# A change to a kernel

A Trainium2 kernel in raw Bass. Each change is traced through the code before it is run; then its result is given, and at the end why.

## The inputs

From the reference program:

~~~python
D_MODEL = 1024
BATCH = 1
SEQ = 256
DEPTH = 2
N_HEADS = 16
HEAD_DIM = D_MODEL // N_HEADS
N_KV_GROUPS = 4
HEADS_PER_GROUP = N_HEADS // N_KV_GROUPS
N_BRANCH = 3
CMP_LEN = 32
CMP_STRIDE = 16
CMP_HIDDEN = 4 * HEAD_DIM
SLC_LEN = 64
SLC_TOP_N = 16
WINDOW = 512
Q_BLOCK = 64
D_FF = 2816
CONV_WIDTH = 3
RMS_EPS = 1e-6
NEG_INF = -1e30
FORCE_SCORE = 1e30
CHUNK = 128
RET_HEADS = 4
RET_QK_DIM = 128
RET_V_DIM = 256
RET_QK_WIDTH = RET_HEADS * RET_QK_DIM
RET_V_WIDTH = RET_HEADS * RET_V_DIM
GMLP_GROUPS = 4
GMLP_WIDTH = D_MODEL
GMLP_GROUP_DIM = GMLP_WIDTH // GMLP_GROUPS
POOL_WINDOWS = (2, 4, 8, 16)
POOL_GROUPS = 4
POOL_WIDTH = D_MODEL
POOL_GROUP_DIM = POOL_WIDTH // POOL_GROUPS
BRANCH_WIDTH = D_MODEL
D_FF_2 = 4 * D_MODEL
N_MOD = 6
ROPE_BASE = 10000.0
EPS = 1e-6
SPLITS = (RET_QK_WIDTH, RET_QK_WIDTH, RET_V_WIDTH, RET_V_WIDTH,
          GMLP_WIDTH, GMLP_WIDTH, POOL_WIDTH, N_BRANCH * D_MODEL)
_drawn_inputs = setup_inputs
def setup_inputs(seed=0):
    out = dict(first_inputs(seed))
    for name, value in second_inputs(seed + 1).items():
        if name != "x":
            out[name + "_2"] = value
    return out
def setup_inputs(seed=0):
    import zlib
    import numpy as np
    out = dict(_drawn_inputs(seed))
    spreads = {}
    factors = {'ada_b': 2.719,
     'kv_norm_g': 2.944,
     'kv_ada_b': 8.0,
     'cmp_pos': 3.071,
     'b_ada_2': 3.435,
     'norm1_2': 8.0,
     'norm2_2': 6.572,
     'bs_gmlp_2': 4.803,
     'vnorm_gmlp_2': 26.484,
     'b_pool_2': 43.888,
     'pool_scale_2': 4.109,
     'final_norm_2': 7.955}
    for name, (base, spread) in spreads.items():
        noise = np.random.default_rng([zlib.crc32(name.encode()), seed]).standard_normal(out[name].shape)
        drawn = base * np.exp(spread * noise) if base else spread * noise
        out[name] = jnp.asarray(drawn.astype(out[name].dtype))
    for name, factor in factors.items():
        out[name] = (out[name] * factor).astype(out[name].dtype)
    return out
~~~

## The kernel

This version passes the check below. Parts that the changes do not touch are left out, as marked.

~~~python
from contextlib import ExitStack
import numpy as np
import concourse.bass as bass
from concourse import mybir
F32 = mybir.dt.float32
F32R = mybir.dt.float32r
I32 = mybir.dt.int32
ALU = mybir.AluOpType
ACT = mybir.ActivationFunctionType
AX = mybir.AxisListType
P = 128
D = 1024
T = 256
KT = D // P
DEPTH = 2
D_FF = 2816
FFN_STEPS = D_FF // 256
D_FF_2 = 4 * D
FF2_STEPS = D_FF_2 // 256
HEADS, DH, GROUPS = 16, 64, 4
R = HEADS // GROUPS
N_CMP = (T - 32) // 16 + 1
NEG = -1e30
EPS = 1e-6
RING = 4
SBUF_TOP = 229344 // 32 * 32
CHUNK = 2048
# ... lines 28 to 34 stand in the diff
CH = {}
for _name, _n in (("ffn00", 3 * FFN_STEPS), ("conv_in", 12), ("conv_out", 4), ("ffn01", 3 * FFN_STEPS),
                  ("kv", 6), ("cmp", 4), ("ffn10", 3 * FFN_STEPS), ("nsa_in", 5), ("nsa_out", 4),
                  ("ffn11", 3 * FFN_STEPS),
                  ("mix0", 48), ("mix0_out", 4), ("ff0", 2 * FF2_STEPS),
                  ("mix1", 48), ("mix1_out", 4), ("ff1", 2 * FF2_STEPS)):
    CH[_name] = _at
    _at += _n
N_CHUNKS = _at
FFN_SEQ = [("in", 0), ("in", 1), ("in", 2)] + [x_ for j in range(FFN_STEPS - 3) for x_ in (("out", j), ("in", j + 3))] + \
    [("out", j) for j in range(FFN_STEPS - 3, FFN_STEPS)]
FF2_SEQ = [("in", j) for j in range(5)] + [x_ for j in range(FF2_STEPS - 5) for x_ in (("out", j), ("in", j + 5))] + \
    [("out", j) for j in range(FF2_STEPS - 5, FF2_STEPS)]
HEAD = 4
FIRST_SEQ = [("head", 0), ("in", HEAD)] + \
    [x_ for j in range(FFN_STEPS - HEAD - 1) for x_ in (("out", j), ("in", j + HEAD + 1))] + \
    [("out", j) for j in range(FFN_STEPS - HEAD - 1, FFN_STEPS)]
FFN_AT, FF2_AT, FIRST_AT = {}, {}, {}
for _seq, _places, _in in ((FFN_SEQ, FFN_AT, 2), (FF2_SEQ, FF2_AT, 1), (FIRST_SEQ, FIRST_AT, 2)):
    _at = 0
    for _x in _seq:
        _places[_x] = _at
        _at += {"in": _in, "out": 1, "head": KT}[_x[0]]
FIRST_TILES = [t_ for k in range(KT) for t_ in (KT + k, k)]
HID0 = {}
_at = 0
for _name, _n in (("ffn00", FFN_STEPS), ("ffn01", FFN_STEPS), ("ffn10", FFN_STEPS), ("ffn11", FFN_STEPS),
                  ("ff0", FF2_STEPS), ("ff1", FF2_STEPS)):
    HID0[_name] = _at
    _at += _n
VEC = {}
_v = 0
for _name, _n in (("norm_g", 96), ("ada_b", 144), ("kv_norm_g", 8), ("kv_ada_b", 16), ("b_ada_2", 96),
                  ("norm1_2", 16), ("norm2_2", 16), ("a_conv", 24), ("vnorm", 16), ("b_pool", 16),
                  ("pool_scale", 16), ("final", 8)):
    VEC[_name] = _v
    _v += _n
N_VEC = _v
def slopes():
    return [2.0 ** (-8.0 * (h + 1) / HEADS) for h in range(HEADS)]
def tables():
    f = np.float32
    ident = np.eye(P, dtype=f)
    ones = np.full((P, P), 1.0 / D, f)
# ... lines 79 to 122 left out
def build(nc, I, out, at):
    seen = {}
    ctx = ExitStack()
    with ctx:
        def sb(name, shape, dt=F32):
            return ctx.enter_context(nc.sbuf_tensor(name, shape, dt))
        def sem(name):
            return ctx.enter_context(nc.semaphore(name))
# ... lines 131 to 143 left out
        tmp8 = nc.alloc_sbuf_tensor_at("tmp8", [P, KT, T], F32, offset=mix_at - 4 * KT * T)
# ... lines 145 to 161 left out
        accy = sb("accy", [P, 2, T])
# ... lines 163 to 170 left out
        PY = ctx.enter_context(nc.psum_tensor("PY", [P, 8, T], F32))
        PS = {"A": PA, "B": PB, "Y": PY}
# ... lines 173 to 198 left out
        steps = {"T": sem("tensor_step"), "S": sem("scalar_step"), "V": sem("vector_step"), "G": sem("gpsimd_step")}
        def need(eng, key, mark):
            eng.wait_ge(steps[key], at[key, mark])
# ... lines 202 to 208 left out
        def head_ps(j):
            return (PA[:], PB[:], PY[:, 0:4, :], PY[:, 4:8, :])[j]
# ... lines 211 to 220 left out
        def head_at(n_):
            b_ = 1 if n_ < 4 else n_ % 2
            return flat["B"][:, 512 * b_:512 * b_ + P]
# ... lines 224 to 285 left out
        def ffn_due(name, p):
            rn, a_ = RUN[name][1], 3 if name == "ffn10" else 5
            return min(rn, max(0, p - a_ + 1) * rn // (FFN_AT["in", FFN_STEPS - 1] - a_))
# ... lines 289 to 461 left out
        def _(pe):
            S = Steps(steps["T"], "T", seen)
# ... lines 464 to 470 left out
            def mm3(o_, c_slot, woff, X2, rhs, start, stop):
                xh, xl = X2
                w1, w2_ = whi[c_slot][:, woff:woff + P], wlo[c_slot][:, woff:woff + P]
                nc.tensor.matmul(o_, w1, rhs(xh), start=start, stop=False, skip_group_check=True)
                nc.tensor.matmul(o_, w1, rhs(xl), start=False, stop=False, skip_group_check=True)
                return nc.tensor.matmul(o_, w2_, rhs(xh), start=False, stop=stop, skip_group_check=True)
            def chunk(c, slot, ps, tile, kts, ms, op, k_first, k_last, before=None, tag=None):
                pe.wait_ge(lo_ready, c + 1)
                for kk, k in enumerate(kts):
                    if before:
                        before(k)
                    for m in range(ms):
                        last = mm3(ps[:, m, :], slot, tile(kk, m), (oph[op], opl[op]),
                                   lambda t_, k=k: t_[:, k, :], k == k_first and m % 2 == 0, k == k_last)
                        if tag and k == k_last and m in (1, 3, 5):
                            S(last, f"{tag}.bank{m // 2}")
                last.then_inc(multiplied, 1)
            def group512(c, buf, op, before=None):
                for h in range(2):
                    chunk(c + h, (c + h) % RING, PS[buf], tile_in512, range(4 * h, 4 * h + 4), 4, op, 0, 7, before)
            def zchunk(c, banks, tile, kts, sub, hook=None, half=False, at_=0, done=True):
                pe.wait_ge(lo_ready, c + 1)
                slot = c % RING
                for kk, k in enumerate(kts, at_):
                    if k == 0:
                        need(pe, "V", f"{sub}.wide")
                    need(pe, "S", f"{sub}.zhi{k}")
                    if hook and kk == 1:
                        hook()
                    for m, o_ in enumerate(banks):
                        w_ = slice(tile(kk, m), tile(kk, m) + P)
                        nc.tensor.matmul(o_[:, 0:ZC], whi[slot][:, w_], wide[:, k, :], start=k == 0, stop=False,
                                         skip_group_check=True)
                        nc.tensor.matmul(o_[:, 0:ZC], wlo[slot][:, w_], wide[:, k, :], start=False, stop=False,
                                         skip_group_check=True)
                    need(pe, "V", f"{sub}.zlo{k}")
                    for m, o_ in enumerate(banks):
                        w_ = slice(tile(kk, m), tile(kk, m) + P)
                        last = nc.tensor.matmul(o_[:, 0:T], whi[slot][:, w_], opl["A"][:, k, :], start=False, stop=k == KT - 1,
                                                skip_group_check=True)
                    if half and k == 3:
                        S(last, f"{sub}.zhalf")
                if done:
                    last.then_inc(multiplied, 1)
            def zgroup(c, bufs, tile, sub, hook=None):
                banks = zbanks(bufs)
                for h in range(2):
                    zchunk(c + h, banks, tile, range(4 * h, 4 * h + 4), sub, hook if h == 0 else None)
            def xnorm(sub):
                def products():
                    need(pe, "G", f"{sub}.acc")
                    for h in range(2):
                        last = nc.tensor.matmul(flat["A"][:, 512 * h + 260:512 * h + 260 + P], onesD, accx[:, P * h:P * h + P],
                                                start=True, stop=True, skip_group_check=True)
                    S(last, f"{sub}.ssq")
                return products
# ... lines 527 to 537 stand in the diff
                take("Y")
                for q in range(4):
                    if before:
                        before(2 * q)
                    out_rows(c + q, (2 * q, 2 * q + 1), op, 2 * q, q == 0, q == 3, tag if q == 3 else None)
            def idle(n):
                for _ in range(n):
                    nc.tensor.matmul(flat["A"][:, 0:P], ident, onesD, start=True, stop=True)
            def lo_of(tag):
                return lambda k: need(pe, "V", f"{tag}.lo{k}")
            def ffn(name, tag, z, op="A", between=None):
                c0 = CH[name]
                h0 = HID0[name]
                for kind, j in FFN_SEQ:
                    p_ = c0 + FFN_AT[kind, j]
                    if kind == "out":
                        pe.wait_ge(hid_lo, h0 + j + 1)
                        if j == 0:
                            take("Y")
                        out_rows(p_, (0, 1), "B", 2 * (j % 2), j == 0, j == FFN_STEPS - 1, tag if j == FFN_STEPS - 1 else None)
                    elif z and j < 2:
                        bufs = ("AB", "Y")[j]
                        for n_ in bufs:
                            take(n_)
                        zgroup(p_, bufs, tile_ffn_in, tag, xnorm(tag) if j == 1 else None)
                        for n_ in bufs:
                            by(n_, "V", f"{tag}.z{j}")
                    else:
                        buf = "AB"[j % 2]
                        take(buf)
                        for h in range(2):
                            chunk(p_ + h, (p_ + h) % RING, PS[buf], tile_ffn_in, range(4 * h, 4 * h + 4), 4, op, 0, 7,
                                  lo_of(tag) if j == (2 if z else 0) else None)
                            if between and j == 0:
                                between[h]()
                        freed[buf] = (hid_made, h0 + j + 1)
            def ff2(l, tag):
                c0 = CH[f"ff{l}"]
                h0 = HID0[f"ff{l}"]
                for kind, j in FF2_SEQ:
                    p_ = c0 + FF2_AT[kind, j]
                    if kind == "out":
                        pe.wait_ge(hid_lo, h0 + j + 1)
                        if j == 0:
                            take("Y")
                        out_rows(p_, (0, 1), "B", 2 * (j % 4), j == 0, j == FF2_STEPS - 1, tag if j == FF2_STEPS - 1 else None)
                    elif j < 4:
                        if j != 3:
                            take("ABY"[j])
                        zchunk(p_, zbanks("AB" if j < 2 else "Y")[2 * (j % 2):2 * (j % 2) + 2], tile_in256, range(8), tag,
                               xnorm(tag) if j == 1 else None, j == 3)
                        if j != 2:
                            by("ABYY"[j], "V", f"{tag}.z{j}")
                    else:
                        buf = "AB"[j % 2]
                        take(buf)
                        chunk(p_, p_ % RING, PS[buf], tile_in256, range(8), 2, "A", 0, 7, lo_of(tag) if j == 4 else None)
                        freed[buf] = (act_made, h0 + j + 1)
            def boundary(sub, nsub):
                take("A")
# ... lines 598 to 610 stand in the diff
                    nc.tensor.matmul(PB[:, 0, 0:P], onesD, sd[:, 0:P], start=True, stop=True, skip_group_check=True)
                    need(pe, "S", f"{sub}.diag")
                    S(nc.tensor.matmul(PB[:, 0, P:T], onesD, sd[:, P:T], start=False, stop=True, skip_group_check=True), f"{sub}.root")
                    by("B", "S", f"{sub}.rsty")
                    idle(GAP_X)
                elif nsub == "fin":
                    take("B")
                    need(pe, "V", "fin.acc")
                    for k in range(3, KT):
                        if k > 3:
                            need(pe, "S", f"fin.sq{k}")
                        sq = tmp8[:, k, :] if k > 3 else accx
                        for h in range(2):
                            last = nc.tensor.matmul(PB[:, 2, h:h + 1], sq[:, P * h:P * h + P], one, start=k == 3 and h == 0,
                                                    stop=k == KT - 1, skip_group_check=True)
                    S(last, "fin.ssq")
                    need(pe, "V", "fin.diag")
                    nc.tensor.matmul(PB[:, 0, 0:P], onesD, sd[:, 0:P], start=True, stop=True, skip_group_check=True)
                    need(pe, "S", "fin.diag")
                    S(nc.tensor.matmul(PB[:, 0, P:T], onesD, sd[:, P:T], start=False, stop=True, skip_group_check=True), "fin.root")
            def ffn_first():
                need(pe, "G", "unit")
                pe.wait_ge(crow_in, 16)
                for h in range(2):
                    last = nc.tensor.matmul(flat["A"][:, 512 * h:512 * h + 512], unit, crow1[:, 512 * h:512 * h + 512], start=True,
                                            stop=True)
                S(last, "crow")
                pe.wait_ge(base_in, 16)
                need(pe, "S", "csil0")
                idle(8)
                need(pe, "V", "in.acc")
                for h in range(2):
                    last = nc.tensor.matmul(PB[:, 2, h:h + 1], accx[:, P * h:P * h + P], one, start=h == 0, stop=True,
                                            skip_group_check=True)
                S(last, "in.xssq")
                idle(6)
                need(pe, "V", "in.diag")
                nc.tensor.matmul(PB[:, 0, 0:P], onesD, sd[:, 0:P], start=True, stop=True, skip_group_check=True)
                need(pe, "S", "in.diag")
                S(nc.tensor.matmul(PB[:, 0, P:T], onesD, sd[:, P:T], start=False, stop=True, skip_group_check=True), "in.root")
                for f in range(1, 4):
                    idle(9)
                    pe.wait_ge(ada_used, f)
                need(pe, "S", "in.rstd")
# ... lines 655 to 712 left out
            for kv in range(2):
                for h in range(2):
# ... lines 715 to 718 left out
                    for k in range(8):
                        kk = 8 * h + k
                        wh, wl = whi[slot][:, 256 * k:256 * k + 256], wlo[slot][:, 256 * k:256 * k + 256]
                        xh, xl = (e_[:, kv, kk:kk + 513:8] for e_ in (eh, el))
                        nc.tensor.matmul(o_, xh, wh, start=kk == 0, stop=False, skip_group_check=True)
                        nc.tensor.matmul(o_, xh, wl, start=False, stop=False, skip_group_check=True)
                        last = nc.tensor.matmul(o_, xl, wh, start=False, stop=kk == 15, skip_group_check=True)
# ... lines 726 to 761 left out
            for k in range(KT):
                wh_, wl_ = whi[(c + 2) % RING][:, k * 48:k * 48 + 48], wlo[(c + 2) % RING][:, k * 48:k * 48 + 48]
                for j in range(2):
                    o_ = flat["B"][0:48, 512 * j + 260:512 * j + 388 + 2 * j]
                    xh, xl = wide[:, k, P * j:P * j + P + 2 * j], opl["A"][:, k, P * j:P * j + P]
                    nc.tensor.matmul(o_, wh_, xh, start=k == 0, stop=False, skip_group_check=True)
                    nc.tensor.matmul(o_[:, 0:P], wh_, xl, start=False, stop=False, skip_group_check=True)
                    last = nc.tensor.matmul(o_, wl_, xh, start=False, stop=k == KT - 1, skip_group_check=True)
# ... lines 770 to 772 left out
            def scores(n_):
                ic, a, r = UNITS[n_]
                for b_, kk in enumerate((kslc, kwin)):
                    for u in range(2):
                        last = nc.tensor.matmul(score_at(n_, 2 * u + b_),
                                                qf[u * 64:u * 64 + 64, a * 4 + r, ic * P:ic * P + P],
                                                kk[u * 64:u * 64 + 64, a, 0:(ic + 1) * P], start=True, stop=True)
# ... lines 780 to 798 left out
            def weighted(n_):
# ... lines 800 to 806 left out
                for b_, br in enumerate(("slc", "win")):
                    for jc in range(ic + 1):
                        for u in range(2):
                            g = 2 * a + u
                            last = nc.tensor.matmul(oo[u * 64:u * 64 + 64], vtok[br][:, jc, g * 64:g * 64 + 64],
                                                    ptsb[n_ % 2][:, jc * 4 + 2 * u + b_, :], start=False,
                                                    stop=b_ == 1 and jc == ic, tile_position=(0, 64 * u))
# ... lines 814 to 817 left out
            def out_tiles(k, ms):
                for m in ms:
                    last = mm3(PY[:, m, :], (co + k // 2) % RING, tile_out(k % 2, m), (oph["B"], opl["B"]), lambda t_: t_[:, k, :],
# ... lines 821 to 857 left out
            for n_ in range(1, len(UNITS)):
# ... lines 859 to 864 left out
                elif n_ == 5:
                    need(pe, "S", "ptc0b")
                elif n_ == 9:
# ... lines 868 to 870 left out
                elif n_ > 5:
# ... lines 872 to 919 left out
            for l in range(2):
# ... lines 921 to 927 left out
                def tokens512(name, buf, before=None):
                    nonlocal c
                    take(buf)
                    for h in range(2):
                        slot = c % RING
                        pe.wait_ge(lo_ready, c + 1)
                        for kk in range(4):
                            k = 4 * h + kk
                            if before:
                                before(k)
                            wh, wl = whi[slot][:, 512 * kk:512 * kk + 512], wlo[slot][:, 512 * kk:512 * kk + 512]
                            for j in range(2):
                                o_ = flat[buf][:, 512 * j:512 * j + 512]
                                xh, xl = oph["A"][:, k, j * P:j * P + P], opl["A"][:, k, j * P:j * P + P]
                                nc.tensor.matmul(o_, xh, wh, start=k == 0, stop=False, skip_group_check=True)
                                nc.tensor.matmul(o_, xh, wl, start=False, stop=False, skip_group_check=True)
                                last = nc.tensor.matmul(o_, xl, wh, start=False, stop=k == KT - 1, skip_group_check=True)
# ... lines 945 to 957 left out
                for h in range(4):
                    nc.tensor.matmul(PY[:, 2 * h, :], X0[:, 4 + h, 0:P], X0[:, h, :], start=True, stop=True)
                    last = nc.tensor.matmul(PY[:, 2 * h + 1, 0:P], X0[:, 4 + h, P:2 * P], X0[:, h, P:2 * P],
# ... lines 961 to 968 left out
                for h in range(4):
                    for e in range(2):
                        t = 2 * h + e
                        nc.tensor.matmul(PY[:, t, :], vt[:, 0, t * P:t * P + P], sd_[:, h, 0:T], start=e == 0, stop=False,
                                         skip_group_check=True)
                        last = nc.tensor.matmul(PY[:, t, P:T], vt[:, 1, t * P:t * P + P], sd_[:, h, T:T + P], start=False,
                                                stop=True, skip_group_check=True)
# ... lines 976 to 981 left out
                for h in range(4):
                    last = nc.tensor.matmul(PA[:, h, :], onesD, t3(rr, 4)[:, h, :], start=h % 2 == 0, stop=True, skip_group_check=True)
# ... lines 984 to 995 left out
                for t in range(8):
                    for n_ in range(2):
                        last = nc.tensor.matmul(PY[:, t, n_ * P:n_ * P + P], vt[:, n_, t * P:t * P + P], wT[:, t // 2, :],
                                                start=t % 2 == 0 and n_ == 0, stop=True, skip_group_check=True)
# ... lines 1000 to 1009 left out
                for g in range(4):
                    for m in range(2):
                        for k in range(2):
                            last = nc.tensor.matmul(PY[:, 2 * g + m, :], wp[:, g, k, m * P:m * P + P],
                                                    t3(X[3], 8)[:, 2 * g + k, :], start=m == 0 and k == 0, stop=k == 1,
                                                    skip_group_check=True)
# ... lines 1016 to 1020 left out
                out1024(c, "A", f"b{l}0", lambda k, l=l: need(pe, "V", f"b{l}.mlo{k // 4}"))
                by("Y", "V", f"b{l}0.u7")
                boundary(f"b{l}0", f"b{l}1")
                ff2(l, f"b{l}1")
                by("Y", "V", f"b{l}1.u7")
                boundary("b01" if l == 0 else "b11", "b10" if l == 0 else "fin")
        @block.scalar
        def _(act):
            S = Steps(steps["S"], "S", seen)
            nxt = [0]
            AC = nc.scalar.activation
            def prep(c, w):
                slot = c % RING
                act.wait_ge(raw_ready[slot], 32 * (c // RING + 1))
                if c >= RING:
                    act.wait_ge(multiplied, c - (RING - 1))
                AC(whi[slot][:, 0:w], raw[slot][:, 0:w], ACT.Copy).then_inc(hi_ready, 1)
            def prep_to(c):
                while nxt[0] < min(c, N_CHUNKS):
                    prep(nxt[0], 384 if nxt[0] == CH["nsa_in"] + 2 else CHUNK)
                    nxt[0] += 1
            def prep_part(c, i):
                assert c == nxt[0]
                slot, w = c % RING, (384 if c == CH["nsa_in"] + 2 else CHUNK) // 4
                if i == 0:
                    act.wait_ge(raw_ready[slot], 32 * (c // RING + 1))
                    act.wait_ge(multiplied, c - (RING - 1))
                ins = AC(whi[slot][:, i * w:i * w + w], raw[slot][:, i * w:i * w + w], ACT.Copy)
                if i == 3:
                    ins.then_inc(hi_ready, 1)
                    nxt[0] += 1
            def load_table(func):
                act.wait_ge(steps["S"], S.n)
                S(AC(warm[:], epsc[:], func))
            def pre(sub, src, free=None, after=None):
                for k in range(KT):
                    if k == 4 and after:
                        prep_to(after)
                    need(act, "V", f"{sub}.t{k}")
                    if free:
                        free(k)
                    S(AC(oph["A"][:, k, :], src[:, k, :], ACT.Identity, bias=B_(sub)[:, k:k + 1]), f"{sub}.hi{k}")
            def boundary(sub, nsub, c_done, c_next):
                first = not sub.startswith("b")
# ... lines 1065 to 1076 stand in the diff
                    S(AC(tokn[:, 0:2], PB[:, 2, 0:2], ACT.Sqrt, bias=epsq[:], scale=1.0 / D ** 3), f"{sub}.ysd")
                    need(act, "V", f"{sub}.recip")
                    S(AC(sd[:, P:T], ident, ACT.Copy, scale=tokn[:, 3:4]), f"{sub}.diag")
                    need(act, "V", f"{sub}.u0")
                    S(AC(rsty[:], PB[:, 0, :], ACT.Copy), f"{sub}.rsty")
                for k in range(KT):
                    need(act, "V", f"{sub}.x{k}")
                    if nsub != "fin":
                        if not first:
                            act.wait_ge(multiplied, c_done - (1 if k < 6 else 0))
                        S(AC(oph["A"][:, k, :], x[:, k, :], ACT.Copy, scale=A_(nsub)[:, k:k + 1]), f"{nsub}.zhi{k}")
                    S(AC(tmp8[:, k, :], x[:, k, :], ACT.Square), f"{nsub}.sq{k}")
                    if first and k < 4:
                        prep_part(c_next + 2, k)
                prep_to(c_next + 3)
                if nsub == "fin":
                    for k in range(KT):
                        if k == 4:
                            need(act, "T", "fin.ssq")
                            S(AC(tokn[:, 0:2], PB[:, 2, 0:2], ACT.Sqrt, bias=epsq[:], scale=1.0 / D ** 3), "fin.ysd")
                            need(act, "V", "fin.recip")
                            S(AC(sd[:, P:T], ident, ACT.Copy, scale=tokn[:, 3:4]), "fin.diag")
                        S(AC(t10[:, k, :], x[:, k, :], ACT.Copy, scale=V("final", k, 1)), f"fin.g{k}")
            def xroot(nsub):
                need(act, "T", f"{nsub}.ssq")
                S(AC(sd[:].rearrange("p (h t) -> p h t", h=2), zspare, ACT.Sqrt, bias=epsc[:]), f"{nsub}.sd")
            def zcopy(name, dst, scale=None):
                need(act, "V", f"{name}.z")
                for m in range(4):
                    S(AC(dst[m], zt[:, m, :], ACT.Identity, bias=zb[:, m:m + 1], scale=1.0 if scale is None else scale[:, m:m + 1]), name)
            def ffn(name, tag, z):
                c0 = CH[name]
                h0 = HID0[name]
                if not z:
                    prep_to(c0 + 3)
                def high(j):
                    act.wait_ge(hid_made, h0 + j + 1)
                    if j >= 2:
                        act.wait_ge(multiplied, c0 + FFN_AT["out", j - 2] + 1)
                    b_ = 2 * (j % 2)
                    AC(oph["B"][:, b_:b_ + 2, :], hidf[:], ACT.Copy).then_inc(hid_hi, 1)
                for kind, j in FFN_SEQ:
                    p_ = c0 + FFN_AT[kind, j]
                    if kind == "out":
# ... lines 1121 to 1155 left out
            def ff2(l, tag):
                c0 = CH[f"ff{l}"]
                h0 = HID0[f"ff{l}"]
                def high(j):
# ... lines 1160 to 1162 left out
                    b_ = 2 * (j % 4)
                    AC(oph["B"][:, b_:b_ + 2, :], gact[:], ACT.Square).then_inc(hid_hi, 1)
                    act.wait_ge(hid_lo, h0 + j)
                    AC(hidf[:], gact[:], ACT.Square).then_inc(hid_made, 1)
                for kind, j in FF2_SEQ:
# ... lines 1168 to 1176 left out
                    elif j > 3:
# ... lines 1178 to 1194 left out
            def ffn_first():
# ... lines 1196 to 1199 left out
                for i in range(2):
                    act.wait_ge(x_in[i], 16)
                    S(AC(tmp8[:, 4 * i:4 * i + 4, :], x[:, 4 * i:4 * i + 4, :], ACT.Square), f"in.sq{i}")
# ... lines 1203 to 1224 left out
                def high(j):
# ... lines 1226 to 1228 left out
                    b_ = 2 * (j % 4)
                    AC(oph["B"][:, b_:b_ + 2, :], hidf[:], ACT.Copy).then_inc(hid_hi, 1)
# ... lines 1231 to 1388 left out
            for l in range(2):
# ... lines 1390 to 1420 left out
                for h in range(4):
                    S(AC(tmp8[:, 2 * h:2 * h + 2, :], PY[:, 2 * h:2 * h + 2, :], ACT.Square), q_ + f"osq{h}")
# ... lines 1423 to 1429 left out
                for j in range(2):
                    S(AC(vt[:, j, :], st[:, j, :], ACT.Square, accum_out=osd[:, j:j + 1]), q_ + "vsq")
# ... lines 1432 to 1466 left out
        def _(dve):
# ... lines 1468 to 1470 left out
            def own(v):
                dve.wait_ge(steps["V"], v)
            def settle():
                dve.wait_ge(steps["V"], S.n)
# ... lines 1475 to 1482 left out
            def ada_to(n):
                while ran[0] < n:
# ... lines 1485 to 1491 left out
                    nc.vector.tensor_tensor_reduce(slab[SL[g]], slab[SL[g]], crow[:], 1.0, 0.0, ALU.mult, ALU.add,
                                                   accum_out=fresh[:, col:col + 1]).then_inc(ada_used, 1)
                    ran[0] += 1
            def mods(name):
                g0, n = ADA0[name]
                dve.wait_ge(ada_used, g0 + n)
                for b in range(g0 // 8, (g0 + n) // 8):
                    m0, bias = BLOCKS[b]
                    v = S(TT(mod[:, m0:m0 + 8], fresh[:, 8 * (b % 8):8 * (b % 8) + 8], bias, ALU.add))
                own(v)
                for s_ in SCALES[name]:
                    sh = SUB[s_]["shift"]
                    v = S(STT(A_(s_), mod[:, sh + 8:sh + 16], 1.0, SUB[s_]["g_pre"], ALU.add, ALU.mult), f"{name}.mod")
                for s_ in GATES[name]:
                    sh = SUB[s_]["shift"]
                    if SUB[s_]["g_post"] is not None:
                        v = S(STT(G_(s_), mod[:, sh + 16:sh + 24], SUB[s_]["w"], SUB[s_]["g_post"], ALU.mult, ALU.mult),
                              f"{s_}.gate")
                    else:
                        v = S(TS(G_(s_), mod[:, sh + 16:sh + 24], 1.0, None, ALU.mult))
                own(v)
            def inverse(tag):
                need(dve, "S", f"{tag}.sd")
                settle()
                own(S(nc.vector.reciprocal(rstd[:], sd[:]), f"{tag}.r"))
            def pre(sub, src, after=None):
                def low(k):
                    need(dve, "S", f"{sub}.hi{k}")
                    S(STT(opl["A"][:, k, :], src[:, k, :], B_(sub)[:, k:k + 1], oph["A"][:, k, :].bitcast(F32),
                          ALU.add, ALU.subtract), f"{sub}.lo{k}")
                for k in range(KT):
                    S(STT(src[:, k, :], x[:, k, :], A_(sub)[:, k:k + 1], rstd[:], ALU.mult, ALU.mult), f"{sub}.t{k}")
                    if k > 0:
                        low(k - 1)
                    if k == 4 and after:
                        if callable(after):
                            after()
                        else:
                            prep_to(after)
                low(KT - 1)
            def zevac(name, bufs, rows=P, scale=None):
                for i, n_ in enumerate(bufs):
                    n = 4 if n_ == "Y" else 2
                    ps = flat[n_].rearrange("p (m e) -> p m e", e=512)
                    v = S(TT(zt[:, 2 * i:2 * i + n, :], ps[:, :, 0:T], rstd[:].unsqueeze(1).broadcast_to([P, n, T]), ALU.mult))
                    v = S(nc.vector.tensor_reduce(zb[:, 2 * i:2 * i + n], ps[:, :, T:ZC], AX.X, ALU.add), f"{name}.z")
                if scale:
                    own(v)
                    S(TS(zt[:], zt[:], scale, None, ALU.mult))
                    S(TS(zb[:], zb[:], scale, None, ALU.mult), f"{name}.z")
            def widened(nsub):
                own(S(nc.vector.tensor_copy(wide[:, :, T:T + 1], B_(nsub).unsqueeze(2))))
                S(TT(wide[:, :, T + 1:ZC], B_(nsub).unsqueeze(2), wide[:, :, T:T + 1].bitcast(F32), ALU.subtract), f"{nsub}.wide")
            def boundary(sub, nsub, c_done, c_next):
                first = not sub.startswith("b")
                if nsub != "fin":
                    widened(nsub)
                prep_to(c_next + (2 if first else 1))
                def low(k):
                    need(dve, "S", f"{nsub}.zhi{k}")
# ... lines 1552 to 1563 stand in the diff
                    def u(k):
                        if k == 0:
                            need(dve, "T", f"{sub}.root")
                            return S(TT(tmp8[:, 0, :], zt[:, 0, :], PB[:, 0, :], ALU.mult), f"{sub}.u0")
                        need(dve, "S", f"{sub}.rsty")
                        return S(STT(tmp8[:, k, :], PY[:, k, :], G_(sub)[:, k:k + 1], rsty[:], ALU.mult, ALU.mult), f"{sub}.u{k}")
                    def add(k, v):
                        own(v)
                        S(TT(x[:, k, :], x[:, k, :], tmp8[:, k, :], ALU.add), f"{sub}.x{k}")
                    add(0, u(0))
                    v = u(1)
                    low(0)
                    for k in range(1, KT):
                        add(k, v)
                        if k + 1 < KT:
                            v = u(k + 1)
                        if k > 1:
                            low(k - 1)
                    low(KT - 1)
                else:
                    for k in range(KT):
                        if k == 4:
                            prep_to(c_next + 2)
                        if k < KT - 2:
                            need(dve, "T", f"{sub}.y{k // 2}")
                        else:
                            dve.wait_ge(multiplied, c_done)
                        seen["V", f"{sub}.u{k}"] = S(STT(x[:, k, :], PY[:, k, :], G_(sub)[:, k:k + 1], x[:, k, :], ALU.mult, ALU.add),
                                                     f"{sub}.x{k}")
                        if nsub == "fin":
                            if 1 < k < 5:
                                need(dve, "S", f"fin.sq{k - 1}")
                                settle()
                                S(TT(accx[:], tmp8[:, 0, :] if k == 2 else accx[:], tmp8[:, k - 1, :], ALU.add), "fin.acc")
                        elif k > 0:
                            low(k - 1)
                    if nsub != "fin":
                        low(KT - 1)
                        prep_to(c_next + 2)
            def ffn(name, tag, z):
                c0 = CH[name]
                h0 = HID0[name]
                r0, rn = RUN[name]
                def some(p_):
                    ada_to(r0 + ffn_due(name, p_ - c0))
                def low(j):
                    dve.wait_ge(hid_hi, h0 + j + 1)
                    b_ = 2 * (j % 2)
                    TT(opl["B"][:, b_:b_ + 2, :], hidf[:], oph["B"][:, b_:b_ + 2, :].bitcast(F32), ALU.subtract).then_inc(hid_lo, 1)
                if not z:
                    prep_to(c0 + 3)
                for kind, j in FFN_SEQ:
                    p_ = c0 + FFN_AT[kind, j]
                    if kind == "out":
# ... lines 1618 to 1623 left out
                        elif j == FFN_STEPS - 3:
# ... lines 1625 to 1630 left out
                    if z and j < 2:
# ... lines 1632 to 1637 left out
                        else:
                            settle()
# ... lines 1640 to 1646 left out
                        for m in range(2):
                            i_ = STT(hidf[:, m, :], zt[:, 2 + m, :], zb[:, 2 + m:3 + m], gact[:, m, :], ALU.add, ALU.mult)
# ... lines 1649 to 1671 left out
            def angles():
# ... lines 1673 to 1682 left out
                own(S(TS(t1, t1, MAGIC, None, ALU.add)))
                own(S(TS(t1, t1, -MAGIC, None, ALU.add)))
                for cc in (C1, C2, C3):
                    own(S(STT(t0, t1, -cc, t0, ALU.mult, ALU.add)))
                own(S(TS(sin_, t0, 3.1415925, -3.1415925, ALU.min, ALU.max)))
                own(S(TS(t0, sin_, float(np.pi / 2), None, ALU.add)))
                own(S(TS(t1, t0, float(np.pi), -TWO_PI, ALU.is_gt, ALU.mult)))
                own(S(TT(t0, t0, t1, ALU.add)))
                own(S(TS(cos_, t0, 3.1415925, -3.1415925, ALU.min, ALU.max), "ang"))
            def ff2(l, tag):
# ... lines 1693 to 1697 left out
                def zev(j):
# ... lines 1699 to 1702 left out
                    b_ = 2 * (j % 2)
                    S(TT(zt[:, b_:b_ + 2, :], ps[:, :, 0:T], rstd[:].unsqueeze(1).broadcast_to([P, 2, T]), ALU.mult))
                    S(nc.vector.tensor_reduce(zb[:, b_:b_ + 2], ps[:, :, T:ZC], AX.X, ALU.add), f"{tag}.z{j}")
                def hid(j):
                    dve.wait_ge(hid_made, h0 + j + 1)
                    b_ = 2 * (j % 4)
                    TT(opl["B"][:, b_:b_ + 2, :], hidf[:], oph["B"][:, b_:b_ + 2, :].bitcast(F32), ALU.subtract).then_inc(hid_lo, 1)
# ... lines 1710 to 1723 left out
                for kind, j in FF2_SEQ[4:]:
                    p_ = c0 + FF2_AT[kind, j]
                    if kind == "out":
# ... lines 1727 to 1730 left out
                        elif j == FF2_STEPS - 2:
# ... lines 1732 to 1737 left out
            def ffn_first():
                need(dve, "S", "in.sq0")
                S(TT(accy[:], tmp8[:, 0:2, :], tmp8[:, 2:4, :], ALU.add))
                need(dve, "S", "in.sq1")
                v = S(TT(tmp8[:, 4:6, :], tmp8[:, 4:6, :], tmp8[:, 6:8, :], ALU.add))
                own(v)
                own(S(TT(accy[:], accy[:], tmp8[:, 4:6, :], ALU.add)))
                S(TT(accx[:], accy[:, 0, :], accy[:, 1, :], ALU.add), "in.acc")
                dve.wait_ge(vec_in, 16)
                S(STT(osd[:], V("ada_b", 8), 1.0, V("norm_g"), ALU.add, ALU.mult), "in.gb")
# ... lines 1748 to 1753 left out
                for k in range(KT):
                    slot = k % RING
                    for j in range(HEAD):
# ... lines 1757 to 1766 left out
                        if j == 0:
                            need(dve, "S", f"00.hi{k}")
                            S(STT(opl["A"][:, k, :], zt[:, k % 4, :], B_("00")[:, k:k + 1], oph["A"][:, k, :].bitcast(F32),
                                  ALU.add, ALU.subtract), f"00.lo{k}")
                    ada_to(min(16, 2 * k + 6))
                nxt[0] = KT
                def low(j):
                    dve.wait_ge(hid_hi, j + 1)
                    b_ = 2 * (j % 4)
                    TT(opl["B"][:, b_:b_ + 2, :], hidf[:], oph["B"][:, b_:b_ + 2, :].bitcast(F32), ALU.subtract).then_inc(hid_lo, 1)
# ... lines 1777 to 1785 left out
                for kind, j in FIRST_SEQ[1:]:
                    p_ = FIRST_AT[kind, j]
                    if kind == "out":
# ... lines 1789 to 1792 left out
                        elif j == FFN_STEPS - 3:
# ... lines 1794 to 1818 left out
            for g in range(2):
# ... lines 1820 to 1833 left out
                for tap in (1, 2):
                    for n_, t in enumerate(ts):
                        own(v - 3 + n_)
                        S(STT(cy_[:, t, :], cv_[:, t, tap:tap + 256], V("a_conv", 8 * tap + t, 1), cy_[:, t, :],
                              ALU.mult, ALU.add))
# ... lines 1839 to 1895 left out
            settle()
# ... lines 1897 to 1900 left out
            S(nc.vector.tensor_reduce(osd[0:48, 0:1], gz[:, 1, 388:390], AX.X, ALU.add), "gate.z")
            prep_to(c + 5)
            sl_ = slopes()
            def soft(n_):
# ... lines 1905 to 1909 left out
                for u in range(2):
                    for b_ in range(2):
                        x_ = 2 * u + b_
                        S(nc.vector.tensor_tensor_reduce(ssb[n_ % 3][:, x_, 0:W], score_at(n_, x_), dist[:, T - W:T],
                                                         -sl_[(2 * a + u) * R + r], 3.0e38, ALU.add, ALU.min,
# ... lines 1915 to 1926 left out
            def compressed(a, bank):
                need(dve, "T", f"scmp{a}")
                for u in range(2):
                    dst = sc_.rearrange("p i (r x) n -> p i r x n", r=R)[:, :, :, 2 * a + u, :]
                    bia = cbias.rearrange("p i (r x) n -> p i r x n", r=R)[:, :, :, 2 * a + u, :]
                    S(TT(dst, bank[:, u * 512:u * 512 + 120].rearrange("p (i r n) -> p i r n", i=2, r=R), bia, ALU.add), f"scmp{a}")
                settle()
# ... lines 1934 to 1941 left out
            def compressed_scaled(a):
                need(dve, "S", f"cexp{a}")
                e_, m_ = per_half(pc32, a)[:, :, :, 0:N_CMP], per_half(sm, a)
                own(S(nc.vector.tensor_reduce(m_, e_, AX.X, ALU.add)))
# ... lines 1946 to 1961 left out
            v = S(TS(gexp, gexp, 1.0, None, ALU.add))
# ... lines 1963 to 1970 left out
            for n_ in range(1, 16):
# ... lines 1972 to 1976 left out
                if n_ == 1:
                    dve.wait_ge(multiplied, c + 5)
                    zevac("q1", "Y")
                    settle()
# ... lines 1981 to 1995 left out
            for l in range(2):
# ... lines 1997 to 2012 left out
                settle()
# ... lines 2014 to 2016 left out
                own(S(TT(X0, X0, tmp8[:], ALU.add), q_ + "rotk"))
                prep_to(c + 16)
                need(dve, "T", q_ + "sc")
                settle()
                sdm = t3(tmp8[:].rearrange("p a b -> p (a b)")[:, 0:1536], 4)
                own(S(TT(sdm[:, :, 0:T], PY[:].rearrange("p (h e) t -> p h e t", h=4)[:, :, 0, :], decay, ALU.mult)))
                S(TT(sdm[:, :, T:T + P], PY[:].rearrange("p (h e) t -> p h e t", h=4)[:, :, 1, 0:P], decay[:, :, 0:P], ALU.mult),
# ... lines 2024 to 2033 left out
                settle()
                prep_to(c + 24)
                t84 = tmp8[:].rearrange("p (h e) t -> p h e t", e=2)
                for e in range(2):
                    v = S(TT(t84[:, :, e, :], PY[:].rearrange("p (h e) t -> p h e t", e=2)[:, :, e, :], t3(rr, 4), ALU.mult), q_ + "rety")
# ... lines 2039 to 2045 left out
                def merge(b, h, buf, c_in):
                    prep_to(c_in + 4)
                    dve.wait_ge(multiplied, c_in + 2)
                    settle()
# ... lines 2050 to 2053 left out
                    else:
                        own(S(TT(g_, PS[buf][:], g_, ALU.mult), q_ + f"r{b}{h}"))
                        own(S(TT(macc(h), macc(h), g_, ALU.add), q_ + f"m{b}.{h}"))
# ... lines 2057 to 2061 left out
                for k in range(KT):
                    v = S(STT(tmp8[:, k, :].rearrange("p (n t) -> p n t", n=2), PY[:, k, :].rearrange("p (n t) -> p n t", n=2),
                              V("vnorm", 8 * l + k, 1), bs[:, k // 2, :].unsqueeze(1).broadcast_to([P, 2, P]), ALU.mult, ALU.add),
# ... lines 2065 to 2073 left out
                def pool_level(lev, src):
# ... lines 2075 to 2077 left out
                    settle()
                    S(nc.vector.tensor_copy(dst[:, t0:8, 0:sh], src[:, t0:8, 0:sh]))
                    own(S(TT(dst[:, t0:8, sh:T], src[:, t0:8, sh:T], src[:, t0:8, 0:T - sh], ALU.add)))
# ... lines 2081 to 2095 left out
                for k in range(KT):
                    S(TS(tmp8[:, k, :], PY[:, k, :], V("b_pool", 8 * l + k, 1), V("pool_scale", 8 * l + k, 1), ALU.add, ALU.mult),
# ... lines 2098 to 2122 left out
        def _(pool):
            S = Steps(steps["G"], "G", seen)
            def acc_x(nsub):
                for k in range(1, KT):
                    need(pool, "S", f"{nsub}.sq{k}")
                    if k > 1:
                        pool.wait_ge(steps["G"], S.n)
                    S(pool.tensor_tensor(accx[:], tmp8[:, 0, :] if k == 1 else accx[:], tmp8[:, k, :], ALU.add), f"{nsub}.acc")
# ... lines 2131 to 2167 left out
            for k in range(KT):
                need(pool, "G", f"10.x{k}")
                S(pool.tensor_scalar(t10[:, k, :], t10[:, k, :], A_("10")[:, k:k + 1], B_("10")[:, k:k + 1], ALU.mult, ALU.add), f"10.t{k}")
# ... lines 2171 to 2178 left out
            for l in range(2):
# ... lines 2180 to 2183 left out
                for h in range(4):
                    need(pool, "S", f"b{l}.osq{h}")
                    S(pool.tensor_tensor(t3(rr, 4)[:, h, :], tmp8[:, 2 * h, :], tmp8[:, 2 * h + 1, :], ALU.add), f"b{l}.osum")
# ... lines 2187 to 2243 left out
~~~

## The check

Each version is built for the chip and then run in the instruction-level simulator with its race detector on. The run must end, and the outputs must be finite and agree with the reference within bounds. A version can fail by a data race, a semaphore race, a deadlock, NaN or inf, wrong values, a read of memory that it has not written, or a refusal by the build. The simulator fills memory that was never written with NaN and refuses most reads of bytes that still belong to an earlier tile.

## Change 1, to the kernel above

~~~diff
--- before.py
+++ after.py
@@ -28,7 +28,7 @@
 SLABS = 6
 POOL_WINDOWS = (2, 4, 8, 16)
 CONV_ORDER = (0, 1, 2, 4, 3, 5)
-GAP_Y = 5
+GAP_Y = 4
 GAP_X = 7
 ZC = T + 2
 _at = 0
@@ -527,11 +527,15 @@
             def out_rows(c, kts, op, k0, first, final, tag=None):
                 pe.wait_ge(lo_ready, c + 1)
                 slot = c % RING
+                alone = tag is not None and not tag.startswith("b")
+                parts = [(0, 1), (2, 3), (4,), (6,), (5,), (7,)] if alone else [(0, 1), (2, 3), (4, 5), (6, 7)]
                 for a_, b_ in [(kk, m) for kk in range(2) for m in range(KT)] if tag is None else \
-                        [(kk, 2 * q + m) for q in range(4) for kk in range(2) for m in range(2)]:
+                        [(kk, m) for part in parts for kk in range(2) for m in part]:
                     last = mm3(PY[:, b_, :], slot, tile_out(a_, b_), (oph[op], opl[op]), lambda t_, k=k0 + a_: t_[:, k, :],
                                first and a_ == 0 and b_ % 2 == 0, final and a_ == 1)
-                    if tag and a_ == 1 and b_ in (1, 3, 5):
+                    if alone and a_ == 1 and b_ in (1, 3, 4, 5, 6):
+                        S(last, f"{tag}.tile{b_}")
+                    elif tag and a_ == 1 and b_ in (1, 3, 5):
                         S(last, f"{tag}.y{b_ // 2}")
                 last.then_inc(multiplied, 1)
             def out1024(c, op, tag, before=None):
@@ -598,13 +602,13 @@
                 if not sub.startswith("b"):
                     take("B")
                     need(pe, "V", f"{sub}.acc")
-                    for i in range(3):
+                    for i in range(2):
                         if i == 1:
-                            need(pe, "S", f"{sub}.ysq3")
-                        sq = tmp8[:, 5 + i, :] if i else accy[:, 0, :]
+                            need(pe, "S", f"{sub}.ysq7")
+                        sq = tmp8[:, 7, :] if i else accy[:, 0, :]
                         for h in range(2):
                             last = nc.tensor.matmul(PB[:, 2, h:h + 1], sq[:, P * h:P * h + P], one, start=i == 0 and h == 0,
-                                                    stop=i == 2, skip_group_check=True)
+                                                    stop=i == 1, skip_group_check=True)
                     S(last, f"{sub}.yssq")
                     idle(GAP_Y)
                     need(pe, "V", f"{sub}.diag")
@@ -1065,12 +1069,12 @@
                 load_table(ACT.Sqrt)
                 prep_to(c_next + 2)
                 if first:
-                    for q in range(4):
-                        if q < 3:
-                            need(act, "T", f"{sub}.y{q}")
+                    for a_, b_ in ((0, 1), (2, 3), (4, 4), (6, 6), (5, 5), (7, 7)):
+                        if b_ < 7:
+                            need(act, "T", f"{sub}.tile{b_}")
                         else:
                             act.wait_ge(multiplied, c_done)
-                        S(AC(tmp8[:, 2 * q:2 * q + 2, :], PY[:, 2 * q:2 * q + 2, :], ACT.Square), f"{sub}.ysq{q}")
+                        S(AC(tmp8[:, a_:b_ + 1, :], PY[:, a_:b_ + 1, :], ACT.Square), f"{sub}.ysq{b_}")
                     need(act, "V", f"{sub}.gate")
                     S(AC(zt[:, 0, :], PY[:, 0, :], ACT.Copy, scale=G_(sub)[:, 0:1]), f"{sub}.y0g")
                     need(act, "T", f"{sub}.yssq")
@@ -1552,12 +1556,13 @@
                     S(STT(opl["A"][:, k, :], x[:, k, :], A_(nsub)[:, k:k + 1], oph["A"][:, k, :].bitcast(F32),
                           ALU.mult, ALU.subtract), f"{nsub}.zlo{k}")
                 if first:
-                    for q in range(1, 3):
-                        need(dve, "S", f"{sub}.ysq{q}")
-                        settle()
-                        S(TT(accy[:], tmp8[:, 0:2, :] if q == 1 else accy[:], tmp8[:, 2 * q:2 * q + 2, :], ALU.add), f"{sub}.acc")
+                    need(dve, "S", f"{sub}.ysq3")
                     settle()
-                    S(TT(accy[:, 0, :], accy[:, 0, :], accy[:, 1, :], ALU.add), f"{sub}.acc")
+                    own(S(TT(accy[:], tmp8[:, 0:2, :], tmp8[:, 2:4, :], ALU.add)))
+                    own(S(TT(accy[:, 0, :], accy[:, 0, :], accy[:, 1, :], ALU.add)))
+                    for m in (4, 6, 5):
+                        need(dve, "S", f"{sub}.ysq{m}")
+                        own(S(TT(accy[:, 0, :], accy[:, 0, :], tmp8[:, m, :], ALU.add), f"{sub}.acc"))
                     need(dve, "S", f"{sub}.ysd")
                     own(S(nc.vector.reciprocal(tokn[:, 2:4], tokn[:, 0:2]), f"{sub}.recip"))
                     S(TS(sd[:, 0:P], ident, tokn[:, 2:3], None, ALU.mult), f"{sub}.diag")
~~~

### Trace

1. Hunks in order.
 - `GAP_Y` goes from 5 to 4: one fewer filler matmul on `flat["A"]` per first-kind boundary.
 - `out_rows`: for a tag not starting with "b", the PY tile order becomes 0,1 / 2,3 / 4 / 6 / 5 / 7. The marks become `tile1, tile3, tile4, tile6, tile5` on the tensor step semaphore.
 - PE `boundary`: the token sum takes two sources, `accy[:, 0, :]` and `tmp8[:, 7, :]`, after `ysq7`.
 - ACT `boundary`: six squares instead of four, following the new marks, into the same slots of `tmp8`.
 - DVE `boundary`: `accy` is built from tiles 0 to 3 and then tiles 4, 6, 5.

2. `GAP_Y`: `idle(GAP_Y)` only repeats a matmul into `flat["A"][:, 0:P]`, and `take("A")` heads the boundary. Nothing reads that result in the printed lines. A shorter filler changes time, not order.

3. Does the "b" path stay the same? With `alone` false, `parts` is four pairs, and `(kk, m) for part in parts for kk in range(2) for m in part` gives (0,0),(0,1),(1,0),(1,1),(0,2) and so on, which matches the old comprehension. The marks `y0..y2` still fire at b_ = 1, 3, 5 with a_ = 1. DVE's `need(dve, "T", f"{sub}.y{k // 2}")` is met as before.

4. The alone path by hand, for a final chunk. First trips: tile 0 then tile 1 for kk = 0, both again for kk = 1, three matmuls each; `tile1` fires after twelve matmuls. Tiles 2 and 3 follow, then `tile3`. Then tile 4, six matmuls, `tile4`; tile 6, six, `tile6`; tile 5, six, `tile5`; tile 7, six, `last.then_inc(multiplied, 1)`. Tile 7 has no S mark, so the last instruction carries only the `multiplied` increment. ACT's waits run 1, 3, 4, 6, 5 and then `multiplied` for 7, the same order as the increments. No wait is circular. `first` is false on a last chunk (j = FFN_STEPS-1, or q = 3), so no `start` flag clears written-bits in the reordered tiles.

5. Do all producers of a non-"b" PY give the new marks? `ffn` and `out1024` pass their tag to `out_rows`. The attention output goes through `out_tiles`, whose tail and callers are left out (lines 821 to 857 and 872 to 919). Whether its last rows use `out_rows` cannot be seen, so this is set aside.

6. Is the sum complete? DVE waits `ysq3`, and since ACT is a strict FIFO the count also covers `ysq1`. `accy = tmp8[0:2] + tmp8[2:4]`, then row 0 plus row 1, then m = 4, 6, 5, each waiting its own `ysq{m}`, with `own(...)` between dependent adds. PE adds `tmp8[:, 7, :]` after `ysq7`. All eight tiles count once. With i in 0, 1, `start` is at i = 0, h = 0 and `stop` at i = 1, so column 1 overwrites on clear bits, as it did with three sources.

7. Could PE read `accy` too early? `need(pe, "V", f"{sub}.acc")` uses a mark now given three times per boundary. The old code likewise gave `.acc` more than once and needed the final sum, so the mark resolves to the last one, and each new add is followed by `own`. The later write of `tmp8[:, 7, :]` by `u(7)` comes after `root`, which PE issues after the token sums. That reuse stays ordered.

8. PSUM banks of PY: `[P, 8, T]` F32 with T = 256 puts 1 KiB per tile in a partition, so two tiles share a 2 KiB bank: (0,1), (2,3), (4,5), (6,7). The old marks fired only when a whole bank was complete, so each ACT square read a bank PE had left. Is that still so? ACT now does `need(act, "T", f"{sub}.tile4")` and reads `PY[:, 4:5, :]`, bank 2, while PE has still to write tile 5, also bank 2, all 128 partitions. Bank 3 has the same shape: ACT reads tile 6 after `tile6`, and PE later writes tile 7.

9. What holds PE back from tile 5 until `ysq4` has completed? The loop body in `out_rows` has `pe.wait_ge(lo_ready, c + 1)` before the loop and no wait inside it; `mm3` is three bare matmuls. PE's next wait on ACT is in `boundary`, `need(pe, "S", f"{sub}.ysq7")`, after tile 7. So no semaphore orders ACT's read of tile 4 before PE's write of tile 5, nor the read of tile 6 before the write of tile 7. The only separation is one interposed tile of six matmuls.

10. Is that separation enough? By the Trainium skill's PSUM page, a TensorE write and a ScalarE read in one bank and quadrant at once collide even at disjoint columns, and the hardware neither stalls nor arbitrates; the guard has to be a semaphore per bank and quadrant. By the skill's rates, a 256-column read costs ACT about (172 + 256)/1.2 = 357 ns, and six 256-column matmuls at one column per 2.4 GHz cycle about 640 ns. In an undisturbed run the two would likely miss each other by a few hundred ns. ACT may come late, though: it first runs `load_table` and `prep_to(c_next + 2)`, and nothing makes PE wait for it.

11. Does the printed code otherwise order such pairs? Yes: `need(act, "V", f"{sub}.u0")` stands before ACT copies `PB[:, 0, :]`, which DVE reads in `u(0)`. Two reads have no data dependency, so that wait serves only to keep two engines off one bank. The new pairs lack such a wait.

12. Weighing. The arithmetic, marks, wait order and operand legality close. What stays open is bank 2 (ACT on tile 4 against PE on tile 5) and bank 3 (tile 6 against tile 7), which no semaphore orders. Bank 2 is met first. A detector that judges order should report it as a data race of the bank kind; only one that judges simulated overlap of time would let it through. The forecast is a PSUM bank race at the first boundary of the first kind.

Verdict before the run: it fails with a data race (chance of passing: 35 in 100).

### Result

The version failed with a data race.

~~~text
PsumBankConflict: PSUM bank conflict (core 0): Activation READ(PY) and the earlier PE WRITE(PY) both use PSUM bank 6, partitions 0-31, and nothing orders them: the earlier instruction is PE instruction #1625 and engine Activation is only synchronized with PE instructions through #1613.
Prior Instruction I-2847 :  PE Matmult out=[dt.float32@PY_set+1280:[[2048, 128], [1, 256]]] in=[dt.float32r@opB_hi_set+1280:[[2048, 128], [1, 256]], dt.float32r@wlo0_53_set+1664:[[2048, 128], [1, 128]]] start_tensor_calc=False stop_tensor_calc=True tile_size=(128, 128) tile_position=(0, 0)  update:S[tensor_step]++1
Current Instruction I-18954 : ACT Activation wait:S[tensor_step]>=9 out=[dt.float32@tmp8_57_set+1024:[[2048, 128], [1, 256]]] in=[dt.float32@PY_set+1024:[[2048, 128], [1, 256]], 0, 1, 0] func=ActivationFunctionType.Square  update:S[scalar_step]++1
~~~

## Trying a fix

Steps 8 and 9 found this fault. PE #1625, the last matmul of tile 5 (PY+1280), shares bank 6 with ACT's square of tile 4 (PY+1024); ACT is ordered only through #1613, `tile4`. PE must wait for `ysq4` before tile 5 and, likewise, `ysq6` before tile 7.

~~~diff
--- before.py
+++ after.py
@@ -532,4 +532,6 @@
                 for a_, b_ in [(kk, m) for kk in range(2) for m in range(KT)] if tag is None else \
                         [(kk, m) for part in parts for kk in range(2) for m in part]:
+                    if alone and a_ == 0 and b_ in (5, 7):
+                        need(pe, "S", f"{tag}.ysq{b_ - 1}")
                     last = mm3(PY[:, b_, :], slot, tile_out(a_, b_), (oph[op], opl[op]), lambda t_, k=k0 + a_: t_[:, k, :],
                                first and a_ == 0 and b_ % 2 == 0, final and a_ == 1)
~~~

PE now enters tiles 5 and 7 only after ACT has left their banks, while the tile order and six squares stay. The new risk is a cycle: ACT reaches `ysq4` after `prep_to(c_next + 2)`, which asks for `multiplied` of `c_next - 2`, met before the last chunk if `c_next` equals `c_done`. The `ysq6` square needs only `tile6`. A left-out ACT wait, or a tag without this boundary, remains possible but unlikely. Chance of passing: 87 in 100.

The patched version passed the check.

The run confirms that the two waits remove the reported conflict and that no cycle or second fault shows; the patched version was not run on a chip. The patch cures the fault and keeps the tile order, the six squares and the two-source sum. It gives up PE's freedom to write tiles 5 and 7 while ACT squares tiles 4 and 6. The forecast guessed at `c_next`, `c_done` and left-out waits. `GAP_Y` and the `ysq6` wait were not tested alone.

## Why change 1 failed

The rule is the message's and the Trainium skill's PSUM page's: two engines on one bank and quadrant need a semaphore between them.

In the passing kernel ACT waited for marks at the end of each bank, `b_ in (1, 3, 5)`, or for `multiplied`. PE had then left the bank.

A chip has the same missing order. If the accesses overlap, the page gives `PSUM_COLLISION`, status 1004 and wrong data; whether they would overlap is not run.

The trace in hindsight. Steps 8 and 9 decided it: a bank holds two tiles, and the loop holds no wait. The result confirms the tile 4 and 5 pair named first in step 12.

Step 11 is false: "that wait serves only to keep two engines off one bank". `u(0)` itself does `need(dve, "T", f"{sub}.root")`, so waiting for `u0` also orders ACT's copy after PE's root matmul.

The second pair, tile 6 against tile 7, was not reported; the patched version closes it with the wait for `ysq6`.

Step 5 left `out_tiles` open, and step 7's "the mark resolves to the last one" rests on the unprinted `Steps`. Step 10's 640 ns assumes one column per cycle for these float32r matmuls. The runs do not test these one by one.

To carry over. When a change lets a reader start on part of a PSUM bank instead of the whole, count the tiles per bank. Then, if the writer still has work in that bank on a quadrant that the reader uses, find the semaphore that holds it off until the reader has finished.
